# A change to a kernel

A Trainium2 kernel in raw Bass. Each change is traced through the code before it is run; then its result is given, and at the end why.

## The inputs

From the reference program:

~~~python
D_MODEL = 1024
BATCH = 1
SEQ = 256
DEPTH = 2
CTX_LEN = 256
GRID_W = 64
EPS = 1e-6
ROPE_THETA = 10000.0
Q_BLOCK = 128
M_HEADS = 4
M_DH = 96
M_WIDTH = M_HEADS * M_DH
M_CHUNK = 64
M_CONV = 3
A_HEADS = 6
A_KV = 2
A_DH = 64
A_WIDTH = A_HEADS * A_DH
L_HEADS = 4
L_NOPE = 64
L_ROPE = 32
L_QK = L_NOPE + L_ROPE
L_DV = 64
L_QRANK = 256
L_KVRANK = 128
L_WIDTH = L_HEADS * L_DV
MIX_WIDTH = M_WIDTH + A_WIDTH + L_WIDTH
IN_SIZES = (M_WIDTH, M_WIDTH, M_WIDTH, M_WIDTH, 4 * M_HEADS,
            A_WIDTH, A_KV * A_DH, A_KV * A_DH,
            L_QRANK, L_KVRANK, L_ROPE)
IN_WIDTH = sum(IN_SIZES)
D_FF = 3584
N_EXPERTS = 8
TOP_K = 2
F32 = jnp.float32
kernel_name = 'hybrid_mlstm_gqa_mla_prefix_dit'
_drawn_inputs = setup_inputs
def setup_inputs(seed: int = 0) -> dict:
    key = jax.random.key(seed)
    ks = iter(jax.random.split(key, 32))
    def nrm(shape, scale):
        return jax.random.normal(next(ks), shape, F32) * scale
    def gain(shape):
        return 1.0 + nrm(shape, 0.1)
    nd = (DEPTH + 1) // 2
    nm = DEPTH // 2
    d = D_MODEL
    gate_offset = jnp.tile(jnp.repeat(jnp.array([0.0, 3.0], F32), M_HEADS), 2)
    return {
        'x': nrm((BATCH, SEQ, d), 1.0),
        'c': nrm((BATCH, d), 1.0),
        'ctx': nrm((BATCH, CTX_LEN, d), 1.0),
        'c_ctx': nrm((d,), 1.0),
        'mod_w': nrm((DEPTH, d, 6 * d), 0.5 * d ** -0.5),
        'mod_b': nrm((DEPTH, 6 * d), 0.01),
        'norm_mix': gain((DEPTH, d)),
        'norm_ffn': gain((DEPTH, d)),
        'w_in': nrm((DEPTH, d, IN_WIDTH), d ** -0.5),
        'm_conv': nrm((DEPTH, M_CONV, 2 * M_WIDTH), M_CONV ** -0.5),
        'm_gate_b': gate_offset + nrm((DEPTH, 4 * M_HEADS), 0.5),
        'm_norm': gain((DEPTH, M_WIDTH)),
        'a_qnorm': gain((DEPTH, A_DH)),
        'a_knorm': gain((DEPTH, A_DH)),
        'l_cq_norm': gain((DEPTH, L_QRANK)),
        'l_ckv_norm': gain((DEPTH, L_KVRANK)),
        'l_wuq': nrm((DEPTH, L_QRANK, L_HEADS * L_QK), L_QRANK ** -0.5),
        'l_wukv': nrm((DEPTH, L_KVRANK, L_HEADS * (L_NOPE + L_DV)), L_KVRANK ** -0.5),
        'l_qnorm': gain((DEPTH, L_QK)),
        'l_knorm': gain((DEPTH, L_QK)),
        'w_out': nrm((DEPTH, MIX_WIDTH, d), MIX_WIDTH ** -0.5),
        'ffn_wg': nrm((nd, d, D_FF), d ** -0.5),
        'ffn_wu': nrm((nd, d, D_FF), d ** -0.5),
        'ffn_wd': nrm((nd, D_FF, d), D_FF ** -0.5),
        'moe_router': nrm((nm, d, N_EXPERTS), d ** -0.5),
        'moe_wg': nrm((nm, N_EXPERTS, d, D_FF), d ** -0.5),
        'moe_wu': nrm((nm, N_EXPERTS, d, D_FF), d ** -0.5),
        'moe_wd': nrm((nm, N_EXPERTS, D_FF, d), D_FF ** -0.5),
    }
def setup_inputs(seed=0):
    import zlib
    import numpy as np
    out = dict(_drawn_inputs(seed))
    spreads = {}
    factors = {'mod_b': 3.657,
     'm_norm': 2.774,
     'a_qnorm': 8.0,
     'a_knorm': 8.0,
     'l_cq_norm': 8.0,
     'l_ckv_norm': 6.788,
     'l_qnorm': 8.0,
     'l_knorm': 8.0}
    for name, (base, spread) in spreads.items():
        noise = np.random.default_rng([zlib.crc32(name.encode()), seed]).standard_normal(out[name].shape)
        drawn = base * np.exp(spread * noise) if base else spread * noise
        out[name] = jnp.asarray(drawn.astype(out[name].dtype))
    for name, factor in factors.items():
        out[name] = (out[name] * factor).astype(out[name].dtype)
    return out
~~~

## The kernel

This version passes the check below. Parts that the changes do not touch are left out, as marked.

~~~python
from contextlib import ExitStack
import numpy as np
import concourse.bass as bass
from concourse import mybir
F32 = mybir.dt.float32
F32R = mybir.dt.float32r
I32 = mybir.dt.int32
U32 = mybir.dt.uint32
ALU = mybir.AluOpType
ACT = mybir.ActivationFunctionType
AX = mybir.AxisListType
P = 128
NT = 4
TOK = NT * P
D = 1024
KT = D // P
EPS = 1e-6
DEPTH = 2
MH, MD = 4, 96
MW = MH * MD
AH, AKV, AD = 6, 2, 64
LH, NOPE, ROPE = 4, 64, 32
# ... lines 23 to 34 left out
C_TRI, C_ONE, C_IOTA, C_END = 1792, 1920, 2048, 2304
G_M, G_AQ, G_AK, G_LQ, G_LK, G_GB, G_END = 0, 384, 448, 512, 608, 704, 720
W_Q, W_K, W_OG, W_GQA, W_AVCQ, W_CKV, W_MV = (0, 384), (384, 384), (1152, 400), (1552, 512), (2064, 384), (2448, 160), (768, 384)
ROWS_OF_W = (W_AVCQ, W_CKV, W_OG, W_GQA, W_MV)
# ... lines 39 to 67 left out
        self.at = {}
    def add(self, name, bank):
        self.at[name] = (bank, self.count[bank])
# ... lines 71 to 85 left out
def plan_banks():
    plan = BankPlan()
# ... lines 88 to 93 left out
    for L in range(DEPTH):
# ... lines 95 to 124 left out
        for k in range(KT):
            plan.add(("outT", L, k), k % 4)
        for g in gs:
            for half in range(2):
                plan.add(("gateA", L, g, half), 4 + half)
        for half in range(2):
            for t in query_tiles(L):
                plan.add(("out", L, half, t), 4 * half + t)
        for k in range(KT):
            plan.add(("norm", L, "f", k), k % 4)
        if L == 0:
            for j in range(NJ):
                for kind in ("G", "U", "Y0", "Y1"):
                    for t in range(NT):
                        plan.add((kind, j, t), (0 if kind in ("G", "Y0") else 4) + t)
            for g in gs:
                for half in range(2):
                    plan.add(("gateF", L, g, half), 4 + half)
        else:
            for t in range(2):
                plan.add(("router", t), 4 + t)
            plan.add(("pos",), 4)
            for half in range(2):
                plan.add(("gateF", L, 1, half), 6 + half)
    return plan
# ... lines 150 to 172 left out
def build(nc, a, consts, out):
    plan = plan_banks()
# ... lines 175 to 178 left out
    with ExitStack() as ctx:
# ... lines 180 to 182 left out
        def sem(name):
            if name not in sems:
                sems[name] = ctx.enter_context(nc.semaphore(name))
            return sems[name]
# ... lines 187 to 191 left out
        def over(name, under, at, shape):
            return nc.alloc_sbuf_tensor_at(name, shape, F32R, offset=places[under] + 4 * at)
# ... lines 194 to 196 left out
        X = sb("X", [P, NT, D])
        hT = placed_sb("hT", [P, KT * TOK])
        bigA = placed_sb("bigA", [P, NT * D])
        bigB = placed_sb("bigB", [P, 8 * 512])
        cst = sb("cst", [P, C_END])
        gains = sb("gains", [P, DEPTH, G_END])
        scr = placed_sb("scr", [P, 2048])
        crow = sb("crow", [4, 2, 512])
        small = sb("small", [P, 360])
        modT = sb("modT", [P, DEPTH, 6, KT, 2])
        cvec = sb("cvec", [P, KT, 2])
# ... lines 208 to 210 left out
        def view(t, at, *dims):
            n = int(np.prod(dims))
            v = t[:, at:at + n]
# ... lines 214 to 218 left out
        PMO = view(mix, 0, NT, 400)
# ... lines 220 to 229 left out
        PROJ = {W_OG: PMO, W_GQA: PG, W_AVCQ: PAVCQ, W_CKV: PCKV, W_MV: PMV}
        HT = view(hT, 0, KT, TOK)
# ... lines 232 to 239 left out
        XN = view(bigA, 0, NT, D)
        OROW = XN
        QR = view(bigA, 0, NT, LH, LQK)
        KR = view(bigA, 1536, NT, LH, LQK)
        rows_f = view(bigA, 3072, 2, 512)
        rows_b = view(hT, 2560, 2, 512)
        MT = view(bigB, 0, 8, TOK)
        YACC = view(bigA, 0, NT, D)
        GBC_A = view(mix, 0, 2, D)
        TMPX = view(mix, 2048, 2, 512)
        TMPK = view(scr, 0, 2, 512)
        ACC = view(bigB, 0, 2, D)
        XTF = view(bigB, 2048, KT, P)
        YROW = view(bigB, 3072, D)
# ... lines 254 to 256 left out
        GBC_F = view(hT, 0, 2, D)
        SQ = view(scr, 0, NT, 512)
        SIL = view(scr, 0, 2, 512)
        H = view(scr, 1024, 512)
        SILF = view(scr, 0, NT, 512)
        MODROW = view(scr, 0, 2, 512)
        MODB = view(scr, 1024, 2, 512)
        ident = cst[:, C_ID:C_ID + P]
        HH, HL = over("HH", "hT", 0, [P, KT, TOK]), over("HL", "bigB", 0, [P, KT, TOK])
# ... lines 266 to 272 left out
        def tiny(n):
            at_small[0] += n
            assert at_small[0] <= 360
            return small[:, at_small[0] - n:at_small[0]]
        normG = tiny(32).rearrange("p (l w k) -> p l w k", l=2, w=2)
        cqG = tiny(6).rearrange("p (l k) -> p l k", l=2)
# ... lines 279 to 285 stand in the diff
        LG = tiny(16).rearrange("p (t e) -> p t e", t=2)
        RT = tiny(64).rearrange("p (k e) -> p k e", k=8)
        MX, IDXF = tiny(8), tiny(4)
        wts = tiny(4)
        TOT = tiny(8)
        rt = sb("rt", [P, 3, 2, 9])
        SELM, COMB, POS = rt[:, 0], rt[:, 1], rt[:, 2]
        OH = view(scr, 0, 2, 8)
        bank = [ctx.enter_context(nc.psum_tensor(f"bank{b}", [P, 512], F32)) for b in range(8)]
        bank_full = [sem(f"bank_full{b}") for b in range(8)]
# ... lines 296 to 299 left out
        def take_out(eng, name):
            b, n = plan.at[name]
            eng.wait_ge(bank_full[b], n + 1)
            return bank[b], bank_free[b]
        def evacuated(eng, name):
            b, n = plan.at[name]
            eng.wait_ge(bank_free[b], n + 1)
        FFN_STRIDE = 2
        def ffn_at(kind, j, t):
            b, n = plan.at[(kind, 0, t)]
            return b, j * FFN_STRIDE + n
        SC_PER, GA_PRO = 4, 2
        def moe_base(p, b):
            per_pass = NE * MOE_USES[b] + ((GA_PRO + SC_PER) if b == 5 else 0)
            return plan.count[b] + p * per_pass + (GA_PRO if b == 5 else 0)
# ... lines 315 to 337 left out
        for L in range(DEPTH):
            starts["in", L] = len(splits)
            for s, (c0, n) in enumerate((W_Q, W_K) + ROWS_OF_W):
                last = ("conv", L, 4 * s + 3) if s < 2 else ("proj", L, s - 2, NT - 1)
# ... lines 342 to 373 left out
        def is_free(eng, free):
            kind, what = free
            if kind == "product":
                b, n = plan.at[what]
                eng.wait_ge(bank_full[b], n + 1)
            elif kind == "used":
# ... lines 380 to 384 left out
        def moe_src(e, tile):
# ... lines 386 to 390 left out
            else:
                src = w[bass.ds(e * D + 512 * c, 512), FS * j:FS * (j + 1)]
            return src.rearrange("(k p) n -> p k n", p=P)
        def moe_left(eng, p, e, i):
# ... lines 395 to 397 left out
            else:
                b, n = moe_at(p, e, {"g": "G", "u": "U", "d": "Y"}[m], j if m != "d" else c)
                eng.wait_ge(bank_full[b], n + 1)
# ... lines 401 to 433 left out
        def ffn_left(act, j, i):
            if i in (0, 2):
                act.wait_ge(tile_used, j * 2 + (splits[starts["ffn"] + i][2][1]))
            else:
                b, n = ffn_at({1: "G", 3: "U", 4: "Y0", 5: "Y1"}[i], j, NT - 1)
                act.wait_ge(bank_full[b], n + 1)
# ... lines 440 to 456 left out
        def modulated(eng, to, o, L, w, k, g0):
            shift, scale = (0, 1) if w == "a" else (3, 4)
            for g in range(g0, 2):
                cols = slice(256 * g, 256 * (g + 1))
                sc, sh = modT[:, L, scale, k, g:g + 1], modT[:, L, shift, k, g:g + 1]
                if eng is nc.scalar:
                    ins = eng.activation(to[:, cols], o[:, cols], ACT.Identity, scale=sc, bias=sh)
                else:
                    ins = eng.tensor_scalar(to[:, cols], o[:, cols], sc, sh, ALU.mult, ALU.add)
            return ins
        block = ctx.enter_context(nc.Block())
        @block.sync
        def _(sp):
# ... lines 470 to 509 left out
            for t in range(2):
                sp.wait_ge(sem("out_row_ready"), t + 1)
                sp.dma_start(out[0, t * P:(t + 1) * P, :], X[:, 2 + t, :]).then_inc(sem("stored"), 16)
            sp.wait_ge(sem("stored"), 32)
        @block.gpsimd
        def _(pool):
            with nc.allow_non_contiguous_dma("small parameters"):
                pool.dma_start(cst[:, :], consts).then_inc(sem("consts_loaded"), 16)
# ... lines 518 to 523 left out
                for L in range(DEPTH):
                    pool.dma_start(cqG[:, L, 0:2], a["l_cq_norm"][L].rearrange("(k p) -> p k", p=P)).then_inc(sem("params_loaded"), 16)
                    pool.dma_start(cqG[:, L, 2:3], a["l_ckv_norm"][L].rearrange("(k p) -> p k", p=P)).then_inc(sem("params_loaded"), 16)
                    for at, name, n in ((G_M, "m_norm", MW), (G_AQ, "a_qnorm", AD), (G_AK, "a_knorm", AD),
                                        (G_LQ, "l_qnorm", LQK), (G_LK, "l_knorm", LQK), (G_GB, "m_gate_b", 16)):
                        pool.dma_start(gains[:, L, at:at + n], a[name][L].partition_broadcast(P)).then_inc(sem("params_loaded"), 16)
# ... lines 530 to 533 left out
                for L in range(DEPTH):
                    for i in range(12):
                        if L == 0 and i < 2:
                            continue
                        if i < 2:
                            pool.wait_ge(sem("mla_ready0"), 1)
                        else:
# ... lines 541 to 546 stand in the diff
            taken = [0]
            def tile():
                n = taken[0]
                taken[0] += 1
# ... lines 551 to 566 left out
            def product(name):
                b, n = plan.at[name]
                if n:
                    pe.wait_ge(bank_free[b], n)
                return bank[b], bank_full[b]
            def modulation(L, i):
                if i < 12:
                    o, full = product(("mod", L, i))
                    for half in range(2):
                        w = tile()
                        for k in range(4):
                            kk = 4 * half + k
                            mm = pe.matmul(o[0:2, :], cvec[:, kk, :], w[:, k, :], start=kk == 0, stop=kk == KT - 1)
                    mm.then_inc(full, 1)
                if i:
                    evacuated(pe, ("mod", L, i - 1))
# ... lines 583 to 586 left out
            def norm(L, w):
                ts = [t for g in (groups(L) if w == "f" else (0, 1)) for t in (2 * g, 2 * g + 1)]
                pe.wait_ge(sem(f"normed_{L}{w}"), len(ts))
                for k in range(KT):
                    o, full = product(("norm", L, w, k))
# ... lines 592 to 594 left out
            def columns_ready(L, kind, *w):
                evacuated(pe, (kind, L, *w, KT - 2))
                evacuated(pe, (kind, L, *w, KT - 1))
# ... lines 598 to 608 stand in the diff
                                x, y = (w[0][:, k, cols], w[1][:, k, cols]), features(4 * half + k, slice(0, TOK))
                                mm = three(o[0:MD, :], x, y, half + k == 0, half + k == 4)
                            if half:
# ... lines 612 to 614 left out
                for s, (_, n) in enumerate(ROWS_OF_W):
                    rows_product([("proj", L, s, t) for t in range(NT)], range(NT), n)
# ... lines 617 to 669 left out
            def heads(L):
                for g in range(4):
                    evacuated(pe, ("gqaT", L, g))
                for g in range(8):
                    evacuated(pe, ("mlaH", L, g))
                pe.wait_ge(sem(f"qk_ready{L}"), 2)
                def scores(u):
# ... lines 677 to 689 left out
                    for i, (part, mask) in enumerate((("CF", C_MF), ("CB", C_MB))):
                        o, full = product((part, L, u))
                        m0 = mask + (0 if t % 2 else P)
                        pe.matmul(o[:, 0:nk], cst[0:4, C_SEL + h * P:C_SEL + (h + 1) * P], crow[0:4, i, 0:nk],
                                  start=True, stop=False)
                        pe.matmul(o[:, nk - 256:nk], ident, cst[:, m0:m0 + 256], start=False, stop=True).then_inc(full, 1)
                    o, full = product(("S", L, u))
                    pe.matmul(o[:, 0:nk], QK[0:MD, h, rows], QK[0:MD, 4 + h, 0:nk], start=True, stop=True).then_inc(full, 1)
                def turn(u, n):
                    kind, h, t = u
                    src = PA[:, n % 2, :] if kind == "A" else WT
                    if kind == "A":
                        evacuated(pe, ("S", L, u))
# ... lines 703 to 708 left out
                def values(u):
                    kind, h, t = u
                    evacuated(pe, ("T", L, u))
                    o, full = product(("O", L, u))
                    nb = 2 if t < 2 else NT
                    for b in range(nb):
                        if kind == "M":
                            w, v, n = PTM, PMV[:, b, h * MD:(h + 1) * MD], MD
                        elif h < AH:
# ... lines 718 to 745 left out
            def out_project(L):
                pe.wait_ge(sem(f"mix_ready{L}"), 1)
                for k in range(KT):
# ... lines 749 to 754 left out
                for c in range(2):
                    rows_product([("out", L, c, t) for t in query_tiles(L)], query_tiles(L), 512)
            def bank_ready(b, n):
# ... lines 758 to 764 stand in the diff
                        return pair_ap(i % PAIRS, 4, 512)
# ... lines 766 to 771 stand in the diff
                                if not half:
                                    pe.wait_ge(bank_free[b], m)
                                for k in range(4):
                                    mm = three(bank[b][:, :], (w[0][:, k, cols], w[1][:, k, cols]),
                                               features(4 * half + k, slice(0, TOK)), half + k == 0, half + k == 4)
                                if half:
                                    mm.then_inc(bank_full[b], 1)
# ... lines 779 to 796 left out
            def route():
                columns_ready(1, "norm", "f")
                for t in range(2):
                    o, full = product(("router", t))
                    for k in range(KT):
                        mm = pe.matmul(o[:, 0:NE], HT[:, k, (2 + t) * P:(3 + t) * P], RT[:, k, :], start=k == 0, stop=k == KT - 1)
# ... lines 803 to 806 left out
                tri, one = cst[:, C_TRI:C_TRI + P], cst[:, C_ONE:C_ONE + P]
# ... lines 808 to 813 left out
            def experts(p):
# ... lines 815 to 826 left out
                def expert(e):
                    at = [0]
                    def next_tile():
                        i = at[0]
                        at[0] += 1
# ... lines 832 to 848 left out
                    def down(j):
                        b, n = moe_at(p, e, "HT", j)
                        pe.wait_ge(bank_free[b], n + 1)
                        for c in range(2):
# ... lines 853 to 860 left out
                            mm.then_inc(bank_full[b] if j == NJ - 1 else tile_used, 1)
# ... lines 862 to 900 left out
            pe.wait_ge(sem("consts_loaded"), 16)
# ... lines 902 to 904 left out
            for L in range(DEPTH):
                norm(L, "a")
# ... lines 907 to 910 left out
                norm(L, "f")
# ... lines 912 to 919 left out
        def _(act):
            step = sem("act_step")
            steps = [0]
            def then(ins):
                steps[0] += 1
                ins.then_inc(step, 1)
                act.wait_ge(step, steps[0])
# ... lines 927 to 939 stand in the diff
                first = starts["in", L] if w == "a" else starts["ffn"]
                if w == "a":
                    static_split("ScalarE", first)
                elif L == 0:
                    for i in range(PAIRS):
                        static_split("ScalarE", first + i)
                if (L, w) == (1, "f"):
                    for k in range(0, KT, 2):
                        o, free = take_out(act, ("norm", L, w, k))
                        modulated(act, HT[:, k, :], o, L, w, k, g0).then_inc(free, 1)
                    return
                for k in range(KT):
                    if k > 1:
                        act.wait_ge(sem(f"features_{L}{w}"), k - 1)
                    o, free = take_out(act, ("norm", L, w, k))
                    modulated(act, TMPK[:, k % 2, :], o, L, w, k, g0).then_inc(free, 1)
                if w == "a":
# ... lines 957 to 959 left out
            act.dma_start(X[:, 0:2, :], a["ctx"][0].rearrange("(t p) d -> p t d", p=P)).then_inc(sem("x_loaded"), 16)
            act.dma_start(X[:, 2:4, :], a["x"][0].rearrange("(t p) d -> p t d", p=P)).then_inc(sem("x_loaded"), 16)
            act.wait_ge(sem("cvec_loaded"), 32)
            act.activation(cvec[:, :, :], cvec[:, :, :], ACT.Silu).then_inc(sem("cvec_ready"), 1)
            def project(L):
                work = {W_CKV: square_latents, W_OG: log_sigmoid, W_GQA: square_gqa}
# ... lines 966 to 971 left out
                for s, w in enumerate(ROWS_OF_W):
                    more = s + 1 < len(ROWS_OF_W)
                    if more:
                        static_split("ScalarE", starts["in", L] + 2 * s + 6)
                    for t in (0, 2):
                        o, free = take_out(act, ("proj", L, s, t))
# ... lines 978 to 987 left out
                    elif w in work:
                        work[w](L)
            def silu_of_convolutions(L):
                for h in (4 + 2, 4 + 3):
                    evacuated(act, ("conv", L, h))
                for c in range(2):
                    act.activation(QK[0:MD, 4 * c:4 * c + 4, :], QK[0:MD, 4 * c:4 * c + 4, :], ACT.Silu).then_inc(sem(f"qk_ready{L}"), 1)
            def square_latents(L):
                for t in range(NT):
                    for w in (W_AVCQ, W_CKV):
                        evacuated(act, ("proj", L, ROWS_OF_W.index(w), t))
                act.activation(SQ[:, :, 0:256], PAVCQ[:, :, 128:384], ACT.Square)
                act.activation(SQ[:, :, 256:416], PCKV[:, :, :], ACT.Square).then_inc(sem(f"latent_squares{L}"), 1)
                sqrt_of(L, "latent", grs[:, 0:12])
            def log_sigmoid(L):
# ... lines 1003 to 1008 stand in the diff
                act.wait_ge(sem(f"latent_rotated{L}"), 1)
                act.activation(SQ[:, :, :], PG[:, :, :], ACT.Square).then_inc(sem(f"gqa_squares{L}"), 1)
                sqrt_of(L, "gqa", grs[:, 16:48])
            def prepare(L):
# ... lines 1013 to 1020 left out
                    act.activation(QR[:, t, :, :], o[:, 0:LH * LQK].rearrange("p (h d) -> p h d", h=LH), ACT.Copy).then_inc(free, 1)
                o, free = take_out(act, ("stab", L))
                act.activation(stab[:, :, :, :], o[:, 0:64].rearrange("p (k t h) -> p k t h", k=4, t=4), ACT.Copy, scale=-1.0)\
# ... lines 1024 to 1029 stand in the diff
                act.activation(SQ[:, :, 0:384].rearrange("p t (h d) -> p t h d", h=LH), QR[:, :, :, :], ACT.Square).then_inc(sem(f"mla_squares{L}"), 1)
                act.wait_ge(sem(f"mla_squares_read{L}"), 1)
                act.activation(SQ[:, :, 0:256].rearrange("p t (h d) -> p t h d", h=LH), KR[:, :, :, 0:64], ACT.Square).then_inc(sem(f"mla_squares{L}"), 1)
                sqrt_of(L, "mla", grs[:, 0:48])
# ... lines 1034 to 1036 left out
            def heads(L):
# ... lines 1038 to 1044 left out
                for u in mixer_units(L):
# ... lines 1046 to 1051 left out
                    if kind == "A":
                        act.wait_ge(sem(f"row_max{L}"), n + 1)
                        o, free = take_out(act, ("S", L, u))
                        act.activation(PA[:, n % 2, 0:nk], o[:, 0:nk], ACT.Exp, bias=nmax[:, 0:1],
                                       accum_out=rsum[:, n % 4:n % 4 + 1]).then_inc(free, 1)
# ... lines 1057 to 1062 left out
                    if before[kind]:
                        turned(before[kind])
                    before[kind] = u
                turned(before["A"])
# ... lines 1067 to 1078 stand in the diff
                for k in range(KT):
                    o, _ = take_out(act, ("outT", L, k))
                    act.activation(HH[:, k, t0 * P:], o[:, t0 * P:], ACT.Copy).then_inc(sem(f"mix_rounded{L}"), 1)
# ... lines 1082 to 1090 left out
            def ffn():
                def step(j, more):
                    for i in range(6):
                        if i == 1:
                            for t in range(NT):
                                b, n = ffn_at("G", j, t)
                                act.wait_ge(bank_full[b], n + 1)
# ... lines 1098 to 1110 left out
            def experts(p):
                def gathered(half, b, n):
                    act.wait_ge(bank_full[b], n + 1)
                    for k in range(4):
                        f = 4 * half + k
                        ins = act.activation(XTF[:, f, :], bank[b][:, k * P:(k + 1) * P], ACT.Identity,
                                             scale=modT[:, 1, 4, f, 1:2], bias=modT[:, 1, 3, f, 1:2])
                    ins.then_inc(bank_free[b], 1)
                def expert(e, more):
                    def turned(j):
                        b, n = moe_at(p, e, "HT", j)
                        act.wait_ge(bank_full[b], n + 1)
                        act.activation(TH[:, 0, :], bank[b][:, :], ACT.Copy).then_inc(sem("expert_rounded"), 1)
                    for i, (m, j, c) in enumerate(tiles):
                        if (m, c) == ("g", 1):
                            b, n = moe_at(p, e, "G", j)
                            act.wait_ge(bank_full[b], n + 1)
# ... lines 1128 to 1132 left out
                        if (m, j, c) == ("d", 2, 1):
                            b, n = moe_at(p, e, "ST")
                            act.wait_ge(bank_full[b], n + 1)
# ... lines 1136 to 1140 left out
                        if (m, j) == ("d", NJ - 1):
                            b, n = moe_at(p, e, "Y", c)
                            act.wait_ge(bank_full[b], n + 1)
# ... lines 1144 to 1156 left out
            for L in range(DEPTH):
                norm(L, "a")
# ... lines 1159 to 1164 left out
                norm(L, "f")
# ... lines 1166 to 1177 left out
        def _(dve):
            step = sem("dve_step")
            steps = [0]
            def then(ins):
                steps[0] += 1
                ins.then_inc(step, 1)
                dve.wait_ge(step, steps[0])
# ... lines 1185 to 1190 left out
            dve.wait_ge(sem("consts_loaded"), 16)
            then(dve.memset(rt[:, :, :, :], 0.0))
            def modulation(L, i):
                if i < 12:
                    if i > 1:
                        b, n = plan.at[("modT", L, i - 2)]
                        dve.wait_ge(bank_full[b], n + 1)
# ... lines 1198 to 1200 left out
                if i:
# ... lines 1202 to 1205 left out
                    if s in (1, 4):
                        g = normG[:, L, s // 4, 4 * half:4 * half + 4].unsqueeze(2).broadcast_to([P, 4, 2])
                        ins = dve.scalar_tensor_tensor(out=dst, in0=src, scalar=1.0, in1=g, op0=ALU.add, op1=ALU.mult)
                    else:
                        ins = dve.tensor_copy(dst, src)
                    ins.then_inc(free, 1)
            def norm(L, w):
                g0 = groups(L)[0] if w == "f" else 0
                dve.wait_ge(sem(f"squares_{L}{w}"), NT - 2 * g0)
                mean(L, f"x{w}", rs[:, 2 * g0:NT], ss[:, 2 * g0:NT], D)
                rstd(L, f"x{w}", rs[:, 2 * g0:NT])
                for t in range(2 * g0, NT):
                    dve.tensor_scalar(XN[:, t, :], X[:, t, :], rs[:, t:t + 1], None, ALU.mult).then_inc(sem(f"normed_{L}{w}"), 1)
# ... lines 1219 to 1221 left out
                elif L == 0:
                    for i in range(PAIRS):
                        static_split(rest, first + i)
                if (L, w) == (1, "f"):
                    for k in range(1, KT, 2):
                        o, free = take_out(dve, ("norm", L, w, k))
                        modulated(dve, HT[:, k, :], o, L, w, k, g0).then_inc(free, 1)
                    return
                for k in range(KT):
                    evacuated(dve, ("norm", L, w, k))
                    then(dve.tensor_copy(HH[:, k, :], TMPK[:, k % 2, :]))
                    dve.tensor_tensor(HL[:, k, :], TMPK[:, k % 2, :], HH[:, k, :].bitcast(F32), ALU.subtract)\
                        .then_inc(sem(f"features_{L}{w}"), 1)
# ... lines 1235 to 1265 left out
            def rope(xs, dim, cos_at, sin_at, heads_n, tmp):
                for i in range(2):
                    x, tm = xs(2 + i), tmp(i)
                    for q in range(2):
# ... lines 1270 to 1272 left out
                        for half in range(2):
                            ins = dve.tensor_tensor(to[:, :, half, :], xo[:, :, half, :],
# ... lines 1275 to 1279 left out
            def gates(L):
# ... lines 1281 to 1286 left out
                for d in range(2):
                    ins = dve.scalar_tensor_tensor(out=g[:, :, d, :], in0=f[:, :, d, :], scalar=-1.0, in1=f[:, :, d, :],
                                                   op0=ALU.mult, op1=ALU.min)
                ins.then_inc(sem(f"gate_negated{L}"), 1)
                dve.wait_ge(sem(f"gate_log{L}"), 1)
                lf = LF[:, :, :].rearrange("p t (d h) -> p t d h", d=2)
                for d in range(2):
                    ins = dve.scalar_tensor_tensor(out=lf[:, :, d, :], in0=f[:, :, d, :], scalar=0.0, in1=g[:, :, d, :],
                                                   op0=ALU.min, op1=ALU.subtract)
                ins.then_inc(sem(f"gates_ready{L}"), 1)
            def norm_gqa(L):
# ... lines 1298 to 1307 left out
                for h0, h1, at in ((0, AH, G_AQ), (AH, 8, G_AK)):
                    for t in range(NT):
                        ins = dve.tensor_tensor(heads_v[:, t, h0:h1, :], heads_v[:, t, h0:h1, :],
# ... lines 1311 to 1316 left out
            def norm_latents(L):
# ... lines 1318 to 1320 left out
                then(dve.tensor_reduce(gss[:, 8:12], SQ[:, :, 384:416], AX.X, ALU.add))
# ... lines 1322 to 1325 left out
                for t in range(NT):
                    evacuated(dve, ("proj", L, ROWS_OF_W.index(W_AVCQ), t))
                    evacuated(dve, ("proj", L, ROWS_OF_W.index(W_CKV), t))
                for x, n, at in ((PAVCQ[:, :, 128:384], 256, 0), (PCKV[:, :, 0:128], 128, 4), (PCKV[:, :, 128:160], 32, 8)):
                    ins = dve.tensor_tensor(x, x, grs[:, at:at + 4].unsqueeze(2).broadcast_to([P, NT, n]), ALU.mult)
                ins.then_inc(sem(f"latent_ready{L}"), 1)
# ... lines 1332 to 1338 left out
            def prepare(L):
                ones = cst[0:4, C_ONE:C_ONE + 1]
                for d, (rows, ki, kf) in enumerate(((rows_f, 0, 1), (rows_b, 2, 3))):
# ... lines 1342 to 1350 left out
                    dve.tensor_copy(rinv[0:4, 0:1], fo[0:4, 0:1]).then_inc(f_free, 1)
                    dve.tensor_tensor(crow[0:4, d, :], io[0:4, :], rows[0:4, 0, :], ALU.subtract).then_inc(i_free, 1)
                    evacuated(dve, ("gateT", L, ki))
# ... lines 1354 to 1367 left out
                dve.tensor_reduce(gss[:, 0:16].rearrange(th, t=NT), sq[:, :, :, 0:64], AX.X, ALU.add)
                dve.tensor_reduce(gss[:, 16:32].rearrange(th, t=NT), sq[:, :, :, 64:96], AX.X, ALU.add)\
# ... lines 1370 to 1372 left out
                then(dve.tensor_reduce(gss[:, 32:48].rearrange(th, t=NT), sk, AX.X, ALU.add))
# ... lines 1374 to 1377 left out
                for t in range(NT):
                    evacuated(dve, ("mlaq", L, t))
                for x, n, at in ((QR[:, :, :, 0:64], 64, 0), (QR[:, :, :, 64:96], 32, 16), (KR[:, :, :, 0:64], 64, 32)):
                    r = grs[:, at:at + 16].rearrange(th, t=NT)
                    for t in range(NT):
                        ins = dve.tensor_tensor(x[:, t], x[:, t], r[:, t, :].unsqueeze(2).broadcast_to([P, LH, n]), ALU.mult)
                then(ins)
                for t in range(NT):
                    dve.tensor_tensor(QR[:, t], QR[:, t], gains[:, L, G_LQ:G_LQ + LQK].unsqueeze(1).broadcast_to([P, LH, LQK]), ALU.mult)
                    ins = dve.tensor_tensor(KR[:, t, :, 0:64], KR[:, t, :, 0:64],
                                            gains[:, L, G_LK:G_LK + 64].unsqueeze(1).broadcast_to([P, LH, 64]), ALU.mult)
                then(ins)
# ... lines 1390 to 1395 left out
            def heads(L):
                dve.wait_ge(sem(f"stab_exp{L}"), 1)
                seen = {"A": [], "M": []}
                def head_out(u, n):
                    kind, h, t = u
                    if kind == "A":
                        o, free = take_out(dve, ("O", L, u))
                        then(dve.reciprocal(rinv[:, 0:1], rsum[:, n % 4:n % 4 + 1]))
                        dve.tensor_scalar(OROW[:, t, MW + 64 * h:MW + 64 * (h + 1)], o[:, 0:64], rinv[:, 0:1], None, ALU.mult)\
# ... lines 1405 to 1408 left out
                for u in mixer_units(L):
# ... lines 1410 to 1412 left out
                    if kind == "A":
                        o, _ = take_out(dve, ("S", L, u))
                        dve.tensor_reduce(nmax[:, 0:1], o[:, 0:nk], AX.X, ALU.max, negate=True).then_inc(sem(f"row_max{L}"), 1)
                    else:
                        o, free = take_out(dve, ("S", L, u))
                        evacuated(dve, ("CF", L, u))
                        dve.tensor_tensor_reduce(EF[:, 0:nk], EF[:, 0:nk], o[:, 0:nk], MD ** -0.5, 0.0, ALU.mult, ALU.add, den[:, 0:1])
                        evacuated(dve, ("CB", L, u))
                        dve.tensor_tensor_reduce(EB[:, 0:nk], EB[:, 0:nk], o[:, 0:nk], MD ** -0.5, 0.0, ALU.mult, ALU.add, den[:, 1:2])\
                            .then_inc(free, 1)
                        evacuated(dve, ("S", L, u))
# ... lines 1424 to 1427 left out
                        if d:
                            b, n = plan.at[("T", L, d[-1])]
                            dve.wait_ge(bank_full[b], n + 1)
# ... lines 1431 to 1440 left out
            def out_project(L):
                t0 = query_tiles(L)[0]
                nt = NT - t0
                dve.wait_ge(sem(f"mlstm_squares{L}"), 1)
                then(dve.tensor_reduce(gss[:, 0:4 * nt].rearrange("p (t h) -> p t h", h=MH),
                                       SQ[:, t0:NT, 0:MW].rearrange("p t (h d) -> p t h d", h=MH), AX.X, ALU.add))
                mean(L, "mlstm", grs[:, 0:4 * nt], gss[:, 0:4 * nt], MD)
                rstd(L, "mlstm", grs[:, 0:4 * nt])
                x = OROW[:, t0:NT, 0:MW]
                for t in range(nt):
                    v = OROW[:, t0 + t, 0:MW].rearrange("p (h d) -> p h d", h=MH)
                    ins = dve.tensor_tensor(v, v, grs[:, 4 * t:4 * t + 4].unsqueeze(2).broadcast_to([P, MH, MD]), ALU.mult)
                then(ins)
                then(dve.tensor_tensor(x, x, gains[:, L, G_M:G_M + MW].unsqueeze(1).broadcast_to([P, nt, MW]), ALU.mult))
                dve.wait_ge(sem(f"out_gate{L}"), 1)
                dve.tensor_tensor(x, x, PMO[:, t0:NT, 0:MW], ALU.mult).then_inc(sem(f"mix_ready{L}"), 1)
                first = starts["out", L]
                static_split(rest, first)
                for k in range(KT):
                    o, free = take_out(dve, ("outT", L, k))
                    dve.wait_ge(sem(f"mix_rounded{L}"), k + 1)
                    dve.tensor_tensor(HL[:, k, t0 * P:], o[:, t0 * P:], HH[:, k, t0 * P:].bitcast(F32), ALU.subtract).then_inc(free, 1)
                static_split(rest, first + 1)
                static_split(rest, first + 2)
                for g in groups(L):
                    for half in range(2):
                        evacuated(dve, ("gateA", L, g, half))
                for c in range(2):
                    cols = slice(512 * c, 512 * (c + 1))
                    if c == 0:
                        static_split(rest, first + 3)
                    for t in query_tiles(L):
                        o, free = take_out(dve, ("out", L, c, t))
# ... lines 1474 to 1484 stand in the diff
                            def rest_of_hidden(f):
                                dve.wait_ge(sem("hidden_rounded"), j * 4 + (f + 1))
                                dve.tensor_tensor(TL[:, f, :], SILF[:, f, :], TH[:, f, :].bitcast(F32), ALU.subtract)\
                                    .then_inc(sem("hidden_ready"), 1)
                            for f in range(4):
# ... lines 1490 to 1492 left out
                                dve.wait_ge(bank_full[b], n + 1)
# ... lines 1494 to 1497 left out
                        if i > 3:
                            c = i - 4
                            for t in range(NT):
                                b, n = ffn_at(f"Y{c}", j, t)
                                dve.wait_ge(bank_full[b], n + 1)
                                y = YACC[:, t, 512 * c:512 * (c + 1)]
# ... lines 1504 to 1509 left out
                for half in range(2):
                    for g in range(2):
                        evacuated(dve, ("gateF", 0, g, half))
# ... lines 1513 to 1520 stand in the diff
                    dve.tensor_copy(LG[:, t, :], o[:, 0:NE]).then_inc(free, 1)
                iota = cst[:, C_IOTA:C_IOTA + NE]
                for t in range(2):
                    evacuated(dve, ("router", t))
# ... lines 1525 to 1533 left out
                for t in range(2):
                    for c in range(2):
                        ins = dve.tensor_scalar(OH[:, c, :], iota, IDXF[:, 2 * t + c:2 * t + c + 1], None, ALU.is_equal)
                    then(ins)
# ... lines 1538 to 1541 left out
                dve.tensor_copy(TOT[:, 0:1], wts[:, 0:1]).then_inc(sem("routed"), 1)
                o, free = take_out(dve, ("pos",))
                dve.tensor_copy(POS[:, :, 0:NE], o[:, 0:2 * NE].rearrange("p (t e) -> p t e", t=2))
                then(dve.tensor_reduce(TOT[:, 1:2], o[:, 2 * NE:3 * NE], AX.X, ALU.max))
# ... lines 1546 to 1552 stand in the diff
                        ins = dve.tensor_scalar(dst[:, t, :], cst[:, C_IOTA + p * P:C_IOTA + (p + 1) * P],
                                                POS[:, t, bass.ds(e, 1)], weight[:, t, bass.ds(e, 1)], ALU.is_equal, ALU.mult)
                    return ins
                def tokens(half, b, n):
# ... lines 1557 to 1563 left out
                def scattered(i, b, n):
                    t, c = i // 2, i % 2
                    dve.wait_ge(bank_full[b], n + 1)
                    y = ACC[:, t, 512 * c:512 * (c + 1)]
# ... lines 1568 to 1577 left out
                def expert(e, more):
# ... lines 1579 to 1582 left out
                    for i, (m, j, c) in enumerate(tiles):
# ... lines 1584 to 1588 left out
                        if (m, c) == ("u", 1):
# ... lines 1590 to 1592 left out
                            dve.wait_ge(bank_full[b], n + 1)
# ... lines 1594 to 1614 left out
            def finish():
                for half in range(2):
                    evacuated(dve, ("gateF", 1, 1, half))
                for t in range(2):
                    then(dve.tensor_tensor(ACC[:, t, :], ACC[:, t, :], GBC_F[:, 1, :], ALU.mult))
                    dve.tensor_tensor(X[:, 2 + t, :], X[:, 2 + t, :], ACC[:, t, :], ALU.add).then_inc(sem("out_row_ready"), 1)
# ... lines 1621 to 1627 left out
            for L in range(DEPTH):
                norm(L, "a")
# ... lines 1630 to 1633 left out
                norm(L, "f")
# ... lines 1635 to 1646 left out
def kernel(**inputs):
# ... lines 1648 to 1658 left out
    out = nc.dram_tensor("out", (1, 256, D), F32, kind="ExternalOutput").ap()
# ... lines 1660 to 1662 left out
~~~

## The check

Each version is built for the chip and then run in the instruction-level simulator with its race detector on. The run must end, and the outputs must be finite and agree with the reference within bounds. A version can fail by a data race, a semaphore race, a deadlock, NaN or inf, wrong values, a read of memory that it has not written, or a refusal by the build. The simulator fills memory that was never written with NaN and refuses most reads of bytes that still belong to an earlier tile. The race detector takes semaphore waits and drains, with what follows from them, as order. Queue order serves between TensorE's matmuls and transposes, except in the row-tile case below; on another engine it does not order a compute instruction's write after an earlier compute instruction's read, whatever the distance. It also counts as data races, when nothing orders them, two engines on one PSUM bank and 32-partition quadrant, reads included; two matmuls from different row tiles of one tiling mode into one bank and quadrant; and two Pool instructions in which different Q7 cores both read or both write the same 16 partitions, the cores being counted from each operand's start partition. A wait on an engine's compute instruction covers its earlier compute instructions. Most reads of SBUF or PSUM bytes last written under another tensor's name are refused, padding included.

## Change 1, to the kernel above

~~~diff
--- before.py
+++ after.py
@@ -279,7 +279,7 @@
         ss, rs = tiny(8), tiny(4)
         gss = tiny(48)
         grs = tiny(48)
-        nmax, rsum, rinv = tiny(1), tiny(4), tiny(1)
+        nmax, rsum, rinv, warm = tiny(1), tiny(4), tiny(1), tiny(1)
         den = tiny(2)
         dabs = tiny(2)
         stab = tiny(64).rearrange("p (k t h) -> p k t h", k=4, t=4)
@@ -541,6 +541,12 @@
                             evacuated(pool, ("mod", L, i - 2))
                         pool.dma_start(MODB[0:2, i % 2, :], a["mod_b"][L, 512 * i:512 * (i + 1)].partition_broadcast(2))\
                             .then_inc(sem(f"modb_loaded{i % 2}"), 16)
+                for k in range(KT):
+                    b, n = plan.at["norm", 0, "f", k]
+                    pool.wait_ge(bank_full[b], n + 1)
+                pool.memset(YACC[:, :, :], 0.0).then_inc(sem("sums_cleared"), 1)
+                pool.wait_ge(sem("x_updated_1f"), 1)
+                pool.memset(ACC[:, :, :], 0.0).then_inc(sem("sums_cleared"), 1)
         PARAMS = 16 * (DEPTH * (2 + 6 + 8) + 1)
         @block.tensor
         def _(pe):
@@ -598,11 +604,12 @@
             def features(k, cols):
                 return HH[:, k, cols], HL[:, k, cols]
             def project(L):
-                pe.wait_ge(sem(f"features_{L}a"), KT)
                 for c in range(2):
                     banks = [product(("conv", L, 4 * c + h)) for h in range(4)]
                     for half in range(2):
                         w = split_tile()
+                        if c == 0:
+                            pe.wait_ge(sem(f"features_{L}a"), 4 * half + 4)
                         for h, (o, full) in enumerate(banks):
                             for k in range(4):
                                 cols = slice(h * MD, (h + 1) * MD)
@@ -758,7 +765,6 @@
                 pe.wait_ge(bank_free[b], n)
                 return bank[b], bank_full[b]
             def ffn():
-                pe.wait_ge(sem("features_0f"), KT)
                 def step(j):
                     def split_of(i):
                         pe.wait_ge(split_lo, j * 6 + (starts["ffn"] + i + 1))
@@ -766,6 +772,8 @@
                     for n, kind in enumerate(("G", "U")):
                         for half in range(2):
                             w = split_of(2 * n + half)
+                            if n == 0:
+                                pe.wait_ge(sem("features_0f"), 4 * half + 4)
                             for f in range(4):
                                 b, m = ffn_at(kind, j, f)
                                 cols = slice(f * P, (f + 1) * P)
@@ -927,13 +935,17 @@
             def sqrt_of(L, name, v):
                 act.wait_ge(sem(f"{name}_mean{L}"), 1)
                 act.activation(v, v, ACT.Sqrt).then_inc(sem(f"{name}_root{L}"), 1)
+            def sqrt_ahead():
+                act.activation(warm[:, :], cst[:, C_ONE:C_ONE + 1], ACT.Sqrt)
             def norm(L, w):
                 g0 = groups(L)[0] if w == "f" else 0
                 if L == 0 and w == "a":
+                    act.wait_ge(sem("consts_loaded"), 16)
                     act.wait_ge(sem("x_loaded"), 32)
-                else:
-                    act.wait_ge(sem(f"x_updated_{L}{w}"), 1)
+                sqrt_ahead()
                 for t in range(2 * g0, NT):
+                    if (L, w) != (0, "a"):
+                        act.wait_ge(sem(f"x_updated_{L}{w}"), t - 2 * g0 + 1)
                     act.activation(bigB[:, t * D:(t + 1) * D], X[:, t, :], ACT.Square, accum_out=ss[:, t:t + 1]).then_inc(sem(f"squares_{L}{w}"), 1)
                 sqrt_of(L, f"x{w}", rs[:, 2 * g0:NT])
                 evacuated(act, ("modT", L, 11))
@@ -1003,6 +1015,9 @@
                 act.wait_ge(sem(f"gate_negated{L}"), 1)
                 then(act.activation(gtmp[:, :, :], gtmp[:, :, :], ACT.Exp))
                 act.activation(gtmp[:, :, :], gtmp[:, :, :], ACT.Ln, bias=1.0).then_inc(sem(f"gate_log{L}"), 1)
+                for t in range(NT):
+                    evacuated(act, ("proj", L, ROWS_OF_W.index(W_OG), t))
+                act.activation(PMO[:, :, 0:MW], PMO[:, :, 0:MW], ACT.Sigmoid).then_inc(sem(f"out_gate{L}"), 1)
             def square_gqa(L):
                 for t in range(NT):
                     evacuated(act, ("proj", L, ROWS_OF_W.index(W_GQA), t))
@@ -1024,6 +1039,7 @@
                     .then_inc(free, 1)
                 evacuated(act, ("stab", L))
                 act.activation(stab[:, 2:4, :, :], stab[:, 2:4, :, :], ACT.Exp).then_inc(sem(f"stab_exp{L}"), 1)
+                sqrt_ahead()
                 for t in range(NT):
                     evacuated(act, ("mlaq", L, t))
                     evacuated(act, ("mlakv", L, t))
@@ -1067,12 +1083,12 @@
                 turned(before["M"])
             def out_project(L):
                 t0 = query_tiles(L)[0]
+                sqrt_ahead()
                 last = [u for u in mixer_units(L) if u[0] == "M"][-1]
                 evacuated(act, ("O", L, last))
                 evacuated(act, ("modT", 1, 11))
                 act.activation(SQ[:, t0:NT, 0:MW], OROW[:, t0:NT, 0:MW], ACT.Square).then_inc(sem(f"mlstm_squares{L}"), 1)
                 sqrt_of(L, "mlstm", grs[:, 0:4 * (NT - t0)])
-                act.activation(PMO[:, t0:NT, 0:MW], PMO[:, t0:NT, 0:MW], ACT.Sigmoid).then_inc(sem(f"out_gate{L}"), 1)
                 first = starts["out", L]
                 act.wait_ge(sem(f"mix_ready{L}"), 1)
                 static_split("ScalarE", first)
@@ -1474,11 +1490,14 @@
                         dve.tensor_tensor(TMPX[:, t % 2, :], o[:, :], GBC_A[:, t // 2, cols], ALU.mult).then_inc(free, 1)
                         evacuated(dve, ("out", L, c, t))
                         ins = dve.tensor_tensor(X[:, t, cols], X[:, t, cols], TMPX[:, t % 2, :], ALU.add)
-                        if t % 2:
-                            then(ins) if (c, t) != (1, NT - 1) else None
-                ins.then_inc(sem(f"x_updated_{L}f"), 1)
+                        if c:
+                            ins.then_inc(sem(f"x_updated_{L}f"), 1)
+                            if t % 2 and t < NT - 1:
+                                dve.wait_ge(sem(f"x_updated_{L}f"), t - t0 + 1)
+                        elif t % 2:
+                            then(ins)
             def ffn():
-                then(dve.memset(YACC[:, :, :], 0.0))
+                dve.wait_ge(sem("sums_cleared"), 1)
                 def step(j, more):
                     for i in range(6):
                         if i == 3:
@@ -1513,8 +1532,7 @@
                 evacuated(dve, ("Y1", NJ - 1, NT - 1))
                 for t in range(NT):
                     then(dve.tensor_tensor(YACC[:, t, :], YACC[:, t, :], GBC_F[:, t // 2, :], ALU.mult))
-                    ins = dve.tensor_tensor(X[:, t, :], X[:, t, :], YACC[:, t, :], ALU.add)
-                ins.then_inc(sem("x_updated_1a"), 1)
+                    dve.tensor_tensor(X[:, t, :], X[:, t, :], YACC[:, t, :], ALU.add).then_inc(sem("x_updated_1a"), 1)
             def route():
                 for t in range(2):
                     o, free = take_out(dve, ("router", t))
@@ -1546,7 +1564,7 @@
                 then(dve.tensor_copy(TOT[:, 2:3], o[:, 0:1]))
                 dve.tensor_copy(TOT[:, 3:4], o[:, 0:1]).then_inc(free, 1)
                 dve.tensor_scalar(flag[:, :], TOT[:, 1:2], P + 0.5, None, ALU.is_gt).then_inc(sem("flag_ready"), 1)
-                then(dve.memset(ACC[:, :, :], 0.0))
+                dve.wait_ge(sem("sums_cleared"), 2)
             def experts(p):
                 def one_hot(dst, e, weight):
                     for t in range(2):
~~~

### Trace

1. Hunks in order.
 - `warm` takes one more column of `small`.
 - Pool gains a memset of `YACC` (all of bigA) after the eight ("norm", 0, "f", k) products, and a memset of `ACC` (bigB 0 to 2047) after `x_updated_1f` reaches 1. Both increment `sums_cleared`.
 - PE `project` and `ffn` wait on features by half, at 4 and 8.
 - ACT gains `sqrt_ahead`, and `norm` waits for X tile by tile.
 - The output-gate Sigmoid moves from `out_project` into `log_sigmoid`.
 - DVE increments `x_updated_{L}f` once per tile in c = 1. Its two accumulator memsets become waits.
 - `x_updated_1a` becomes one increment per tile.

2. Space in `small`: 32+6+12+96+7+4+64+16+64+12+4+8 = 325 with `warm`, against the asserted 360. `warm` is [P, 1]. Its source `cst[:, C_ONE]` is loaded before use, because the added `act.wait_ge(sem("consts_loaded"), 16)` precedes the first read. Nobody reads `warm`, so no write follows a read there.

3. Could the `YACC` memset hit XN while PE still transposes it? Pool waits bank_full for k = 0..7. Each of those counts comes from PE work that reads XN, and PE began only after `normed_0f` reached 4. The DVE writes of XN and the PE reads therefore both precede the memset. DVE then waits `sums_cleared` at 1 before it accumulates. The memset is legal on Pool, since bigA is SBUF. Before it Pool waits only on layer 1's modulation loads, and ACT's `out_project` already waits on ("modT", 1, 11), so no cycle shows.

4. Feature waits by half. With c = 0, half 0 waits for 4 and reads HH, HL of k 0..3. Half 1 waits for 8 and reads k 4..7. For c = 1 all 8 are already covered. DVE increments after the HL write of each k, and `then` orders the HH write before it. The conv banks are guarded by `product`, which waits on bank_free. The `ffn` form is the same in its G branch, and U follows G on the PE. That closes.

5. Sigmoid move. `PMO[:, :, 0:MW]` holds columns 0..383 of each 400-wide row, and the gates use the last 16. The added loop waits for all four evacuations of W_OG. DVE waits `out_gate` before its product with `PMO`, and TMPX at mix 2048 lies above PMO's 1600 elements. The other users of `mix` are partly left out, so nothing more is claimed there.

6. DVE tail of `out_project`, L = 0. In c = 1 the increments come at t = 0, 1, 2, 3. After t = 1 DVE waits for 2, which covers the reads of TMPX slots 0 and 1 before t = 2 rewrites slot 0. For L = 1, t0 = 2: c = 0 ends at `then(ins)`, and c = 1 writes each slot once. The c = 0 half of each X tile is earlier on DVE, and a wait on an engine's compute instruction covers its earlier compute instructions. The X values that ACT reads are therefore ordered.

7. What does ACT write at that point? `bigB[:, t * D:(t + 1) * D]` receives the squares. Those bytes are not idle: `HL` is `over("HL", "bigB", 0, [P, KT, TOK])`, so HL[:, k] lies at bigB 512k to 512k+511. Tile t = 2's squares cover 2048..3071, which is HL k = 4 and 5, all token columns. Tile t = 0 covers k = 0, 1 and t = 1 covers k = 2, 3.

8. Who reads HL late? `rows_product([("out", L, c, t) ...], query_tiles(L), 512)` multiplies the rounded mix features by the out weights. Its body is left out. Four splits serve two values of c, so each c has two halves. The printed conv and FFN loops run half, then bank, then four k. On that form the last half of c = 1 in layer 0 runs t = 0 with k 4..7, then t = 1, t = 2 and t = 3, each raising its own bank_full (banks 4, 5, 6, 7).

9. Layer 0, by hand. When bank 4 fills, DVE adds tile 0 and `x_updated_0f` becomes 1. ACT writes bigB 0..1023, HL k 0, 1, which half 0 finished reading before. Tile 1 writes 1024..2047, also done. Tile 2: bank 6 fills, the semaphore becomes 3, and ACT passes `act.wait_ge(sem(f"x_updated_{L}{w}"), t - 2 * g0 + 1)` at 3. It writes 2048..3071. The PE matmuls for t = 3 read HL[:, 4, 384:512], elements 2432..2559, and HL[:, 5, 384:512], 2944..3071, and they come after the t = 2 matmul that raised bank 6. No wait on bank 7 stands between.

10. Did the old code close this? Yes. The single increment followed the last add, after `take_out(dve, ("out", L, 1, NT - 1))`, so every out matmul was complete. The printed new lines leave only tile 3's square behind that wait. Does another line close it? Printed ACT code between `mix_rounded` and `norm` has gaps. `sqrt_ahead` waits for nothing, and `evacuated(act, ("modT", L, 11))` comes after the squares. DVE's wait at t = 1 is for its own count of 2. None reaches the t = 3 matmuls.

11. Layer 1 has the same pattern: t = 2 is the first tile, released at 1, and its squares at 2048..3071 meet the t = 3 reads of HL k 4, 5.

12. Pool's `ACC` memset is released at `x_updated_1f` 1 as well. It covers 0..2047, HL k 0..3. With half outermost those reads precede bank 6's count, since the skill's tensor engine page says matmuls start and complete in program order. ACT's layer 1 squares begin at 2048, so they are disjoint from it. Only the square of tile 2 overlaps a pending read.

13. `x_updated_1a`: the adds come after `evacuated(dve, ("Y1", NJ - 1, NT - 1))`, the last product, so HL is no longer read when the layer 1 squares start. The per-tile counts 1..4 match ACT's waits.

14. Weighing. The overlap in step 9 is the first fault met, in layer 0, and rests on the hidden `rows_product` looping as its printed siblings do. With k outermost and tiles inside, only k = 7 would remain and the overlap would vanish. The sibling form is far likelier. An ACT write against unordered PE reads of the same SBUF bytes should be reported as a data race before any value is compared.

Verdict before the run: it fails with a data race (chance of passing: 17 in 100).

### Result

The version failed with a data race.

~~~text
RaceCondition: Single-core race (core 0)
WRITE(bigB) without proper synchronization with prior op READ(HL_50) which is PE instruction #1783, but this WRITE is only synchronized with PE instructions through #1780.
Prior Instruction I-3571 :  PE Matmult out=[dt.float32@bank7_set:[[512, 128], [1, 512]]] in=[dt.float32r@WBH_55_set:[[2048, 128], [1, 512]], dt.float32r@HL_50_set+2432:[[4096, 128], [1, 128]]] start_tensor_calc=False stop_tensor_calc=False tile_size=(128, 128) tile_position=(0, 0) 
Current Instruction I-7824 : ACT Activation wait:S[x_updated_0f]>=3 out=[dt.float32@bigB_set+2048:[[4096, 128], [1, 1024]], dt.float32@small_set+40:[[360, 128], [1, 1]]] in=[dt.float32@X_set+2048:[[4096, 128], [1, 1024]], 0, 1, 0] func=ActivationFunctionType.Square  update:S[squares_0f]++1
Prior Instruction Traceback:
  File 
~~~

## Trying a fix

Step 9 found it: the Square released by `x_updated_0f` at 3 writes bigB from 2048, while the bank 7 matmul (PE #1783) reads HL at 2432; order ends at #1780. Step 11's layer 1 twin needs the same bank 7 wait. The traceback is cut.

~~~diff
--- before.py
+++ after.py
@@ -947,4 +947,6 @@
                     if (L, w) != (0, "a"):
                         act.wait_ge(sem(f"x_updated_{L}{w}"), t - 2 * g0 + 1)
+                    if w == "f" and t == 2:
+                        take_out(act, ("out", L, 1, NT - 1))
                     act.activation(bigB[:, t * D:(t + 1) * D], X[:, t, :], ACT.Square, accum_out=ss[:, t:t + 1]).then_inc(sem(f"squares_{L}{w}"), 1)
                 sqrt_of(L, f"x{w}", rs[:, 2 * g0:NT])
~~~

`take_out` waits for `bank_full` of the last out product, so tile 2's square follows every HL read in both layers. Tiles 0 and 1 keep their early start. PE alone raises that count and needs nothing from the norm to reach it, so no cycle or semaphore race appears. The remaining risk is a second fault behind the first, in Pool's new memsets or the moved Sigmoid, whose neighbours are partly left out. Chance of passing: 83 in 100.

The patched version passed the check.

The run confirms that the wait for bank 7 closes the race and that no second fault fails the check; it was not run on a chip. The patch cures the fault: tile 2's square now follows the last out product. It gives up that square's overlap with the t = 3 matmuls. The layer 1 wait was not tested alone.

## Why change 1 failed

A wait covers the signalled compute instruction and earlier compute instructions on its engine, not later ones. This comes from the check's rules. Before the change, the single increment after the last add put every out matmul ahead of the squares. The chip is exposed too: the Trainium skill's architecture overview says the engines synchronize only through semaphores and calls unsynchronized access to the same memory a real hazard.

The trace in hindsight. Steps 7 to 10 decided it and hold.

Step 3 is false where it says "Before it Pool waits only on layer 1's modulation loads". The printed loop covers both layers from i = 2 of layer 0 and includes `pool.wait_ge(sem("mla_ready0"), 1)`. The finding is unaffected.

Steps 8, 9, 11, 12 and 14 rested on the left-out body of `rows_product`. The message confirms a bank 7 read of k = 4 past the ordered point. Half-outermost order is likely but not printed.

Step 11's second overlap, in layer 1, was not reported, since the run stopped at layer 0. The patched version's wait orders it as well.

To carry over. When one completion increment becomes one per tile, list every buffer the released instructions read or write, throwaway outputs and overlaid names included. Check that each released read is ordered after the writes of its bytes, and each released write after the earlier reads and writes of its bytes, whether by the early count or, as in the patch, by another wait.
